# A change to a kernel

A Trainium2 kernel in raw Bass. Each change is traced through the code before it is run; then its result is given, and at the end why.

## The inputs

From the reference program:

~~~python
D_MODEL = 1024
BATCH = 1
SEQ = 256
DEPTH = 1
SSD_EXPAND = 2
SSD_D_INNER = SSD_EXPAND * D_MODEL
SSD_HEAD_DIM = 64
SSD_HEADS = SSD_D_INNER // SSD_HEAD_DIM
SSD_GROUPS = 4
SSD_HEADS_PER_GROUP = SSD_HEADS // SSD_GROUPS
SSD_STATE = 128
SSD_CONV = 4
SSD_CHUNK = 128
SSD_CONV_CH = SSD_D_INNER + 2 * SSD_GROUPS * SSD_STATE
SSD_DT_MIN = 0.001
SSD_DT_MAX = 0.1
DA_HEAD_DIM = 64
DA_HEADS = D_MODEL // (2 * DA_HEAD_DIM)
DA_V_DIM = 2 * DA_HEAD_DIM
DA_WIDTH = DA_HEADS * 2 * DA_HEAD_DIM
Q_BLOCK = 128
N_BRANCH = 2
D_FF = 2816
EPS = 1e-6
IN_SIZES = [SSD_D_INNER, SSD_CONV_CH, SSD_HEADS, DA_WIDTH, DA_WIDTH, DA_WIDTH, N_BRANCH * D_MODEL]
D_IN_PROJ = sum(IN_SIZES)
IN_SPLITS = np.cumsum(IN_SIZES)[:-1].tolist()
ROPE_THETA = 10000.0
BLOCK = 128
HEAD_DIM = 64
SWA_HEADS = 8
SWA_KV_HEADS = 2
SWA_GROUP = SWA_HEADS // SWA_KV_HEADS
WINDOW = 128
MLA_HEADS = 8
MLA_NOPE_DIM = 64
MLA_ROPE_DIM = 32
MLA_V_DIM = 64
MLA_QK_DIM = MLA_NOPE_DIM + MLA_ROPE_DIM
def setup_inputs(seed=0):
    out = dict(first_inputs(seed))
    for name, value in second_inputs(seed + 1).items():
        if name != "x":
            out[name + "_2"] = value
    return out
def setup_inputs(seed=0):
    import zlib
    import numpy as np
    out = dict(_drawn_inputs(seed))
    spreads = {}
    factors = {'gate_b': 8.0,
     'ssd_conv_b': 3.617,
     'ffn2_post_g': 3.24,
     'mix_norm_g_2': 8.0,
     'swa_sinks_2': 61.656,
     'q_norm_g_2': 8.0,
     'kv_norm_g_2': 8.0,
     'ffn_norm_g_2': 5.275,
     'final_norm_g_2': 8.237}
    for name, (base, spread) in spreads.items():
        noise = np.random.default_rng([zlib.crc32(name.encode()), seed]).standard_normal(out[name].shape)
        drawn = base * np.exp(spread * noise) if base else spread * noise
        out[name] = __import__('jax').numpy.asarray(drawn.astype(out[name].dtype))
    for name, factor in factors.items():
        out[name] = (out[name] * factor).astype(out[name].dtype)
    return out
~~~

## The kernel

This version passes the check below. Parts that the changes do not touch are left out, as marked.

~~~python
import math
from contextlib import ExitStack
import numpy as np
import concourse.bass as bass
from concourse import mybir
ALU = mybir.AluOpType
ACT = mybir.ActivationFunctionType
AX = mybir.AxisListType
F32 = mybir.dt.float32
F32R = mybir.dt.float32r
BF16 = mybir.dt.bfloat16
P = 128
D = 1024
KD = D // P
NT = 2
# ... lines 16 to 31 left out
RING = 5
UNIT = 2048
# ... lines 34 to 63 left out
U_END = U_FFN3 + len(FF)
# ... lines 65 to 94 left out
    m for m, (k, _, h) in enumerate(XZ) if k == "z" and h == 0)})
# ... lines 96 to 110 left out
N_COLS = _n
ROW = dict(dt_bias=0, a_log=32, skip=64, sinks=96)
N_ROWS = ROW["sinks"] + SWA_HEADS
def tables():
# ... lines 115 to 118 left out
    cols = dict(
# ... lines 120 to 124 left out
    for name, dim in (("a", HD), ("b", ROPE)):
        inv = np.float32(10000.0) ** (-np.arange(0, dim, 2, dtype=np.float32) / np.float32(dim))
        ang = (np.arange(TOK, dtype=np.float32)[:, None] * inv[None, :].astype(np.float32)).astype(np.float32)
        for f, fn in (("cos", np.cos), ("sin", np.sin)):
            t = fn(ang.astype(np.float64)).astype(np.float32)
            cols[f"{f}_{name}"] = t.reshape(NT, P, dim // 2).transpose(1, 0, 2).reshape(P, -1)
    at, n = {}, 0
    for k, v in cols.items():
        at[k] = (n, n + v.shape[1])
        n += v.shape[1]
    return np.concatenate([np.asarray(v, np.float32) for v in cols.values()], 1), at, n
TABLES, T_AT, N_TABLES = tables()
LAST = [slice(0, 384), slice(384, 768), slice(768, 1024)]
# ... lines 138 to 140 left out
        self.eng, self.sem, self.n = eng, sem, 0
# ... lines 142 to 150 left out
def program(nc, w, out):
    with ExitStack() as ctx:
        def sb(name, shape, dt=F32):
            return ctx.enter_context(nc.sbuf_tensor(name, shape, dt))
        def sem(name):
            return ctx.enter_context(nc.semaphore(name))
        WL = sb("WL", [P, RING, UNIT], F32R)
        RAW = nc.alloc_sbuf_tensor_at("RAW", [P, RING, UNIT], F32, offset=nc.sbuf_base - 4 * RING * UNIT)
        WH = sb("WH", [P, RING, UNIT], F32R)
        H = sb("H", [P, NT, D])
        XN = sb("XN", [P, NT, D])
        XT = sb("XT", [P, KD, 2, TOK], F32R)
# ... lines 163 to 172 left out
        COLS = sb("COLS", [P, N_COLS])
# ... lines 174 to 183 left out
        ACC = ctx.enter_context(nc.psum_tensor("ACC", [P, 4, 512], F32))
        PS = [ACC[:, i, :] for i in range(4)]
# ... lines 186 to 189 left out
        SUBLN = COLS[:, GC["subln"]:GC["subln"] + 1]
# ... lines 191 to 221 left out
            n = 10 * (q % 3)
            return [SM[:, n + 2 * k:n + 2 * k + 2] for k in range(5)]
        GPRE = SCR[:, 2048:3072]
        BC = XN[:].rearrange("p t c -> p (t c)")
        SQT = GAIN[:, 0:1024].rearrange("p (j t) -> p j t", j=4)
# ... lines 227 to 238 stand in the diff
        gain_loaded, gpre_loaded, tile_half = map(sem, ("gain_loaded", "pre_gain_loaded", "first_tile_of_pair"))
        chunk_half = sem("chunk_half")
        act_steps, dve_steps, pool_steps = sem("act_steps"), sem("dve_steps"), sem("pool_steps")
        rstd_ok, xn_ok, xn_turned, xt_hi, xt_lo = map(sem, ("rstd_ok", "xn_ok", "xn_turned", "xt_hi", "xt_lo"))
        ident_loaded = sem("ident_loaded")
# ... lines 244 to 281 left out
        def half_of(n):
            return slice((n % 2) * 512, (n % 2 + 1) * 512)
        def beside(r):
            return 2 if r in (2, 4, 6, 8) else 1
        def score_bank(q):
            return 7 if q < SWA_HEADS and q % 2 else 4
        def g2_bank(n, t):
            return (2, 0, 2, 0)[n] + t
        def x_turned_at(t, k):
            if t == 0 and k < 4:
                return PS[(6, 7, 2, 3)[k]][:, 0:P]
            return PS[{(0, 1): 0, (1, 0): 1, (1, 1): 6}[t, k // 4]][:, k % 4 * P:(k % 4 + 1) * P]
        def gate_unit(n):
            return U_GATE + 2 * n - 2 if n else U_GATE0
        def gate_bank(n, t):
            return ((4, 0), (4, 5), (6, 7), (4, 5))[n][t]
        def in2_bank(n, t):
            return ((4, 5), (0, 1), (4, 5))[n][t]
        def z_bank(n, t):
# ... lines 301 to 309 left out
        def _(sp):
            def load(c, src, wide, at=0, total=None):
# ... lines 312 to 314 left out
                if c >= RING:
                    sp.wait_ge(w_used, c - RING + 1)
                sp.dma_start(RAW[:, s, 0:rows * total].rearrange("p (k c) -> p k c", c=total)[:, :, at:at + wide],
                             src.rearrange("(k p) c -> p k c", p=P)).then_inc(raw[s], 16)
            def half_load(c, h, src, ranges):
                at, total = 0, sum(n for _, n in ranges)
# ... lines 321 to 326 left out
            def ffn_loads(u0, gate, up, down):
                for n, (kind, j) in enumerate(FF):
# ... lines 329 to 336 left out
                    if u0 == U_FFN1 and n == 6:
                        sp.dma_start(TAB[:, P:], w["tables"][:, P:]).then_inc(tab_loaded, 16)
                        sp.dma_start(COLS[:, KD:], w["cols"][:, KD:]).then_inc(loaded, 16)
                        sp.dma_start(ROWS[:], w["rows"].partition_broadcast(P)).then_inc(loaded, 16)
# ... lines 341 to 347 left out
                for j in range(n):
                    load(u0 + j, src[256 * j:256 * (j + 1), :], D)
            x_in, x_out = (a.rearrange("o (t p) d -> p (o t) d", p=P) for a in (w["x"], out))
            sp.dma_start(H[:, 0, 0:512], x_in[:, 0, 0:512]).then_inc(x_loaded[0][0], 16)
# ... lines 352 to 358 stand in the diff
                    sp.dma_start(part[:, :, n * 256:(n + 1) * 256],
                                 src[512 + 256 * h:768 + 256 * h, 0:256].rearrange("(k p) c -> p k c", p=P)
                                 ).then_inc(second_loaded[h], 16)
            ffn_loads(U_FFN1, w["ffn1_w_gate"], w["ffn1_w_up"], w["ffn1_w_down"])
# ... lines 363 to 387 left out
            sp.wait_ge(out_ok, 1)
            sp.dma_start(x_out[:, 0, :], XN[:, 0, :]).then_inc(stored, 16)
            sp.wait_ge(out_ok, 2)
            sp.dma_start(x_out[:, 1, BY_ACT:], XN[:, 1, BY_ACT:]).then_inc(stored, 16)
            sp.wait_ge(stored, 48)
        @block.scalar
        def _(act):
            own = Steps(act, act_steps)
            splits = iter(range(U_END))
            def split_hi():
                c = next(splits, None)
# ... lines 399 to 402 left out
                nc.scalar.activation(WH[:, s, 0:n], RAW[:, s, 0:n], ACT.Copy).then_inc(w_hi, 1)
# ... lines 404 to 410 left out
            def h_rstd(n, t):
                if n:
                    act.wait_ge(h_done, NT * (n - 1) + t + 1)
                else:
                    for part in x_loaded[t]:
                        act.wait_ge(part, 16)
                own.wait() if own.n else None
                junk = JUNK if n in (0, 2, 4) else XN[:, t, :]
                own.link(nc.scalar.activation(junk, H[:, t, :], ACT.Square, accum_out=SS[:, t:t + 1]))
                own.link(nc.scalar.activation(RS[:, t:t + 1], SS[:, t:t + 1], ACT.Ln, scale=1.0 / D, bias=EPS))
                nc.scalar.activation(RS[:, t:t + 1], RS[:, t:t + 1], ACT.Exp, scale=-0.5).then_inc(rstd_ok, 1)
            def xn_hi(n, t):
                for q in range(2):
                    act.wait_ge(xn_turned, 4 * n + 2 * t + q + 1)
                    nc.scalar.activation(XTH[:, 4 * q:4 * q + 4, t * P:(t + 1) * P],
                                         PS[6 + q][:].rearrange("p (k c) -> p k c", k=4), ACT.Copy).then_inc(xt_hi, 1)
            def chunk_tile(a, b, t):
                act.wait_ge(w_used, b + 1) if t else act.wait_ge(chunk_half, CHUNK[a] + 1)
            def ffn(f, u0):
                n0 = FF_STEPS * f
                def low_parts(j, n):
# ... lines 432 to 434 left out
                    bank = 2 - 2 * n
                    nc.scalar.activation(LOW[n], TOP[:, bank:bank + 2, TOK:2 * TOK], ACT.Copy).then_inc(low_kept, 1)
# ... lines 437 to 439 left out
                def hidden_hi(j):
                    act.wait_ge(hidden_ok, (FF_STEPS - 1) * f + j)
                    if j == FF_STEPS - 1:
                        nc.scalar.activation(LASTH, US.rearrange("p (k c) -> p k c", k=4), ACT.Copy).then_inc(hT_hi, 1)
                    else:
                        nc.scalar.activation(KTH[:, half_of(j)], US, ACT.Copy).then_inc(hT_hi, 1)
# ... lines 446 to 453 left out
                nc.scalar.activation(KTH[:, half_of(0)], PS[3], ACT.Copy).then_inc(hT_hi, 1)
# ... lines 455 to 509 left out
            def kt_hi(n, prev_unit, scale=1.0):
                act.wait_ge(k_turned, n + 1)
                act.wait_ge(w_used, prev_unit)
                nc.scalar.activation(KTH[:, half_of(n)], PS[7][:], ACT.Copy, scale=scale).then_inc(k_hi, 1)
# ... lines 514 to 526 left out
                        split_hi()
                    elif j == 3:
                        split_hi()
            def x_hi(t, q):
                act.wait_ge(xn_turned, 2 * q + t + 1)
# ... lines 532 to 569 stand in the diff
            split_hi()
            nc.scalar.preload_act_table(ACT.Silu)
            ffn(0, U_FFN1)
            boundary(0, U_FFN1 + len(FF) - 1, True)
            def z_silu(n, a, b):
# ... lines 575 to 577 left out
            for m, (kind, n, h) in enumerate(XZ):
                c = U_XZ + m
                if kind == "x":
                    if n == 6:
                        act.wait_ge(cums, 1)
                        nc.scalar.activation(CUMT[:], PS[3][0:2 * SSD_HEADS, P:2 * P], ACT.Copy).then_inc(cum_kept, 1)
# ... lines 584 to 586 left out
                    for f in range(2):
                        j = 2 * n + f
                        tap = GC["conv_w"] + 3 * XBC_TILES + j
                        ins = nc.scalar.activation(CONV[:, f * TOK:(f + 1) * TOK],
                                                   PS[n % 2][:, f * TOK:(f + 1) * TOK], ACT.Identity,
                                                   scale=COLS[:, tap:tap + 1],
                                                   bias=COLS[:, GC["conv_b"] + j:GC["conv_b"] + j + 1])
# ... lines 594 to 609 left out
                else:
                    split_hi()
                    act.wait_ge(w_used, c + 1)
                    nc.scalar.activation(DT_LOW, PS[7][0:SSD_HEADS, TOK:2 * TOK], ACT.Copy).then_inc(dt_low, 1)
# ... lines 614 to 624 left out
            def qkv(u):
                n = u - U_QKV
                split_hi()
                if n == 13:
                    for t in range(NT):
                        chunk_tile(U_GATE0, U_GATE0 + 1, t)
                        nc.scalar.activation(BUF1[:, t, 0:512], PS[gate_bank(0, t)][:], ACT.Copy).then_inc(gate0_kept, 1)
                elif n == 12:
                    pass
                elif n < 8:
                    act.wait_ge(w_used, u + 1)
                    nc.scalar.activation(QK[:, 2 * (n % 4):2 * (n % 4) + 2, n // 4, :],
                                         PS[q_bank(n)][:].rearrange("p (f t) -> p f t", f=2),
                                         ACT.Copy).then_inc(qkv_kept, 1)
                elif n % 2:
                    for t in range(NT):
                        chunk_tile(u - 1, u, t)
                        nc.scalar.activation(V[:, t, (n - 9) * 256:(n - 7) * 256], PS[v_bank(n // 2 - 4, t)][:],
                                             ACT.Copy).then_inc(qkv_kept, 1)
            qkv(U_QKV)
            u = U_QKV + 1
            for r in range(9):
# ... lines 647 to 655 left out
                if r:
                    n = r - 1
                    if n % 2 == 0:
                        act.wait_ge(ssd_st, n + 1)
                        nc.scalar.activation(STATE, PS[6][:], ACT.Copy).then_inc(state_ok, 1)
# ... lines 661 to 669 left out
            for h in range(9):
                if h:
                    act.wait_ge(p_turned, h)
                    nc.scalar.activation(PT, PS[6][:, 0:384], ACT.Copy).then_inc(p_kept, 1)
                if h < 8:
# ... lines 675 to 679 left out
                    for m in range(2):
                        for i, ks in enumerate((slice(0, P), slice(P, 3 * P))):
# ... lines 682 to 717 left out
            def heads_hi(p):
# ... lines 719 to 723 left out
                nc.scalar.activation(KTH[:, (p % 4) * TOK:(p % 4 + 1) * TOK], PS[6][:, 0:TOK], ACT.Copy).then_inc(o2_hi, 1)
# ... lines 725 to 730 left out
            def uq_keep(n):
                act.wait_ge(w_used, U_UQ + n + 1)
                for t in range(NT):
                    nc.scalar.activation(QM[:, t, 4 * n:4 * n + 4, :].rearrange("p h c -> p (h c)"),
                                         PS[2 - 2 * n + t][:, 0:384], ACT.Copy).then_inc(q_kept, 1)
            def swa_keep(r):
                act.wait_ge(swa_turned, r + 1)
                dst = GAIN[:, r * 512:(r + 1) * 512]
                nc.scalar.activation(dst, PS[(6, 7, 6)[r]][:], ACT.Copy).then_inc(swa_kept, 1)
# ... lines 740 to 744 left out
            def kv_keep(t):
                act.wait_ge(w_used, U_UKV + 1) if t else act.wait_ge(kv_half, 1)
                for h in range(2):
                    nc.scalar.activation(V[:, t, h * 512:(h + 1) * 512], PS[2 * t + h][:], ACT.Copy).then_inc(kv_kept, 1)
            for q in range(6):
                if q % 2:
                    for t in range(NT):
                        chunk_tile(U_IN2 + q - 1, U_IN2 + q, t)
                        nc.scalar.activation(PROJ[:, t, q // 2 * 512:q // 2 * 512 + IN2_W[q // 2]],
                                             PS[in2_bank(q // 2, t)][:, 0:IN2_W[q // 2]], ACT.Copy).then_inc(proj_kept, 1)
# ... lines 755 to 791 left out
            def mla_keep(r):
                act.wait_ge(mla_turned, r + 1)
                nc.scalar.activation(QK[0:MLA_QK, r, :, :], PS[7][0:MLA_QK, :].rearrange("p (a t) -> p a t", a=2),
                                     ACT.Copy).then_inc(mla_kept, 1)
            for q in range(18):
# ... lines 797 to 822 left out
                if 1 <= q <= 16:
# ... lines 824 to 826 left out
                    nc.scalar.activation(PT2[(q - 1) % 2], PS[5][:, 0:384], ACT.Copy).then_inc(p2_kept, 1)
# ... lines 828 to 833 left out
            for p, a in enumerate(LAST):
                act.wait_ge(last_half, p + 1)
                own.wait()
                own.link(nc.scalar.activation(JUNK[:, a], H[:, 1, a], ACT.Square, accum_out=SS[:, 1 + p:2 + p]))
# ... lines 838 to 844 left out
            nc.scalar.activation(XN[:, 1, 0:BY_ACT], XN[:, 1, 0:BY_ACT], ACT.Copy, scale=RS[:, 1:2]).then_inc(out_act, 1)
            act.wait_ge(out_act, 1)
            act.dma_start(out.rearrange("o (t p) d -> p (o t) d", p=P)[:, 1, 0:BY_ACT],
                          XN[:, 1, 0:BY_ACT]).then_inc(stored, 16)
        @block.gpsimd
        def _(pool):
            def gain(name, n=1):
# ... lines 852 to 857 stand in the diff
            pool.wait_ge(h_done, NT)
            gain("ssd_norm_g", 2)
            pool.dma_start(XDT[:, 0:256], w["lam"].partition_broadcast(P)).then_inc(lam_loaded, 16)
            pool.wait_ge(loaded, 32)
# ... lines 862 to 915 left out
        def _(dve):
            own = Steps(dve, dve_steps)
            tt, ts, stt = nc.vector.tensor_tensor, nc.vector.tensor_scalar, nc.vector.scalar_tensor_tensor
            splits = iter(range(U_END))
            def split_lo():
                c = next(splits, None)
# ... lines 922 to 924 left out
                dve.wait_ge(w_hi, c + 1)
                tt(WL[:, s, 0:n], RAW[:, s, 0:n], WH[:, s, 0:n].bitcast(F32), ALU.subtract).then_inc(w_lo, 1)
            def split_beside(m):
                c = next(splits)
                dve.wait_ge(w_hi, c + 1)
                for h in range(2):
                    a = slice(h * UNIT // 2, (h + 1) * UNIT // 2)
                    if U_IN2 + 2 == c:
                        a = slice(h * WIDTH[c] // 2, (h + 1) * WIDTH[c] // 2)
                    ins = tt(WL[:, slot(c), a], RAW[:, slot(c), a], WH[:, slot(c), a].bitcast(F32), ALU.subtract)
                    ins.then_inc(w_lo if h else beside_lo, 1)
            def xn(n, t):
# ... lines 937 to 941 left out
                for q in range(2):
                    a = slice(q * 512, (q + 1) * 512)
                    if n in (1, 3):
                        ins = stt(XN[:, t, a], H[:, t, a], RS[:, t:t + 1], GPRE[:, a], ALU.mult, ALU.mult)
                    else:
                        ins = tt(XN[:, t, a], H[:, t, a], GPRE[:, a], ALU.mult)
                    ins.then_inc(xn_ok, 1)
            def xn_lo(n, t):
                for q in range(2):
                    dve.wait_ge(xt_hi, 4 * n + 2 * t + q + 1)
                    a = (slice(None), slice(4 * q, 4 * q + 4), slice(t * P, (t + 1) * P))
                    tt(XTL[a], PS[6 + q][:].rearrange("p (k c) -> p k c", k=4), XTH[a].bitcast(F32),
                       ALU.subtract).then_inc(xt_lo, 1)
            def ffn(f, u0):
# ... lines 956 to 958 left out
                def sums(j, n, dst):
                    dve.wait_ge(low_kept, 2 * ((FF_STEPS - 1) * f + j - 1) + n + 1)
                    bank = 2 - 2 * n
                    tt(by_block(dst), TOP[:, bank:bank + 2, 0:TOK], LOW[n], ALU.add).then_inc((gate_sum, up_sum)[n], 1)
# ... lines 963 to 965 left out
                def hidden_lo(j):
                    dve.wait_ge(hT_hi, n0 + j + 1)
                    if j == FF_STEPS - 1:
                        tt(LASTL, US.rearrange("p (k c) -> p k c", k=4), LASTH.bitcast(F32),
                           ALU.subtract).then_inc(hT_lo, 1)
                    else:
                        tt(KTL[:, half_of(j)], US, KTH[:, half_of(j)].bitcast(F32), ALU.subtract).then_inc(hT_lo, 1)
# ... lines 973 to 978 left out
                tt(KTL[:, half_of(0)], PS[3], KTH[:, half_of(0)].bitcast(F32), ALU.subtract).then_inc(hT_lo, 1)
# ... lines 980 to 1008 left out
            def residual(m, t):
                dve.wait_ge(y_rs, NT * post_no[m] + t + 1)
                own.wait()
                stt(H[:, t, :], TB, RS[:, 8 + t:9 + t], H[:, t, :],
                    ALU.mult, ALU.add).then_inc(h_done, 1)
            def residual_normed(m, t):
# ... lines 1015 to 1017 left out
                for q in range(2):
                    a = slice(q * 512, (q + 1) * 512)
                    ins = stt(H[:, t, a], TB[:, a], RS[:, 8 + t:9 + t], H[:, t, a], ALU.mult, ALU.add)
# ... lines 1021 to 1025 left out
                    tt(XN[:, t, a], H[:, t, a], GPRE[:, a], ALU.mult).then_inc(xn_ok, 1)
            def add_h(m, unit, t):
                dve.wait_ge(tile_half, HALF[unit - 1]) if t == 0 else dve.wait_ge(w_used, unit + 1)
                for h in range(2):
                    s = H[:, t, h * 512:(h + 1) * 512]
# ... lines 1031 to 1065 left out
            def kt_lo(n, scale=None):
                dve.wait_ge(k_hi, n + 1)
                if scale is None:
                    ins = tt(KTL[:, half_of(n)], PS[7][:], KTH[:, half_of(n)].bitcast(F32), ALU.subtract)
                else:
                    ins = stt(KTL[:, half_of(n)], PS[7][:], scale, KTH[:, half_of(n)].bitcast(F32), ALU.mult, ALU.subtract)
                ins.then_inc(k_lo, 1)
            def chunk_tile(a, b, t):
                dve.wait_ge(w_used, b + 1) if t else dve.wait_ge(chunk_half, CHUNK[a] + 1)
            def products(n0, u0, n, scale=None, turned=False):
                for j in range(n):
                    if j or not turned:
                        kt_lo(n0 + j, scale)
                    if n0 == 8:
                        if 0 < j < n - 1:
                            split_lo()
                    elif j != 2:
                        split_lo()
# ... lines 1084 to 1095 stand in the diff
                for k in range(4):
                    dve.wait_ge(x_first, k + 1) if k < 3 else dve.wait_ge(xt_hi, 1)
                    ins = stt(XTL[:, k, 0:P], x_turned_at(0, k), COLS[:, k:k + 1], XTH[:, k, 0:P].bitcast(F32),
                              ALU.mult, ALU.subtract)
                    ins.then_inc(x_first_lo, 1) if k < 3 else ins.then_inc(xt_lo, 1)
                    a = slice(k * 512, (k + 1) * 512)
# ... lines 1102 to 1119 stand in the diff
            dve.wait_ge(loaded, 32)
            dve.wait_ge(tab_loaded, 16)
            own.link(ts(SUBLN, SUBLN, 1.0 - LAM_INIT, None, ALU.mult))
            boundary(0, U_FFN1 + len(FF) - 1, 1)
            def x_keep(m):
# ... lines 1125 to 1144 left out
            def decay_rates():
# ... lines 1146 to 1159 left out
                own.link(tt(SM[:, 38:39], SM[:, 37:38], SM[:, 36:37], ALU.subtract))
# ... lines 1161 to 1163 left out
            for m, (kind, n, h) in enumerate(XZ):
# ... lines 1165 to 1168 left out
                if kind == "x":
                    dve.wait_ge(conv_1, n + 1)
                    for back in (1, 2, 3):
                        for f in range(2):
                            j = GC["conv_w"] + (CONV_K - 1 - back) * XBC_TILES + 2 * n + f
                            dst = CONV[:, f * TOK + back:(f + 1) * TOK]
                            ins = stt(dst, PS[n % 2][:, f * TOK:(f + 1) * TOK - back], COLS[:, j:j + 1], dst,
# ... lines 1176 to 1198 left out
            for r in range(9):
                if r < 8:
                    g, c = divmod(r, 2)
                    xs = BUF1[:, c, g * GW:(g + 1) * GW]
                    hs = slice(c * 32 + g * HPG, c * 32 + (g + 1) * HPG)
# ... lines 1204 to 1285 left out
            def first_merge(gates, b, signal):
                t, cols = b // 2, slice((b % 2) * 512, (b % 2 + 1) * 512)
                tt(V[:, t, cols], PS[b][:], gates[:, t, cols], ALU.mult).then_inc(signal, 1)
# ... lines 1289 to 1315 left out
            for n in range(4):
# ... lines 1317 to 1320 left out
                cols = slice(n * 512, (n + 1) * 512)
# ... lines 1322 to 1361 left out
            def latent_lo(name, banks, first, last):
                for j, (bank, k) in enumerate(banks):
                    dve.wait_ge(lat_hi, first if j < 2 else last)
                    ins = stt(KTL[:, j * TOK:(j + 1) * TOK], PS[bank][:, k * TOK:(k + 1) * TOK],
                              COLS[:, GC[name] + j:GC[name] + j + 1], KTH[:, j * TOK:(j + 1) * TOK].bitcast(F32),
                              ALU.mult, ALU.subtract)
# ... lines 1368 to 1420 left out
            def heads_lo(p):
                dve.wait_ge(o2_hi, p + 1)
                a = slice((p % 4) * TOK, (p % 4 + 1) * TOK)
                tt(KTL[:, a], PS[6][:, 0:TOK], KTH[:, a].bitcast(F32), ALU.subtract).then_inc(o2_lo, 1)
# ... lines 1425 to 1454 left out
            stt(XN[:, 0, :], H[:, 0, :], RS[:, 0:1], GAIN[:, 0:D], ALU.mult, ALU.mult).then_inc(out_ok, 1)
            dve.wait_ge(w_used, U_END - 1)
            for p, a in enumerate(LAST):
                own.inc(tt(H[:, 1, a], ACC[:, 2:4, :].rearrange("p b c -> p (b c)")[:, a], H[:, 1, a], ALU.add))
            for p, a in enumerate(LAST):
                dve.wait_ge(w_used, U_END) if p == 2 else dve.wait_ge(end_half, p + 1)
                own.wait()
                tt(H[:, 1, a], PS[4 + p][:, 0:a.stop - a.start], H[:, 1, a], ALU.add).then_inc(last_half, 1)
            for p, a in enumerate(LAST):
                dve.wait_ge(last_half, p + 1)
                tt(XN[:, 1, a], H[:, 1, a], GAIN[:, a], ALU.mult).then_inc(out_gained, 1)
# ... lines 1466 to 1469 left out
        def _(pe):
            mm = nc.tensor.matmul
            def turn_normed(n, t, q):
                pe.wait_ge(xn_ok, 4 * (n - 1) + 2 * t + q + 1)
                if t:
                    pe.wait_ge(xt_lo, 4 * n + q + 1)
                for k in range(4):
                    j = 4 * q + k
# ... lines 1478 to 1488 stand in the diff
                turn_normed(n, 0, 1)
            def norm(n, c, beside=None):
                pe.wait_ge(w_lo, c + 1)
                pe.wait_ge(xt_hi, 4 * n + 1)
                ps = PS[4][:, 0:chunk_width(c)]
                for k in range(4):
                    mm(ps, x_hi(k, 0), w_part(WH, c, k), start=k == 0, stop=False)
                    mm(ps, x_hi(k, 0), w_part(WL, c, k), start=False, stop=False)
                pe.wait_ge(xt_lo, 4 * n + 1)
                for k in range(4):
                    mm(ps, x_lo(k, 0), w_part(WH, c, k), start=False, stop=False)
                pe.wait_ge(w_lo, c + 2)
                pe.wait_ge(xt_lo, 4 * n + 2)
                if beside:
                    half(c + 1, 1, 0, 4).then_inc(chunk_half, 1)
# ... lines 1504 to 1506 left out
                    pe.wait_ge(w_lo, c + 3)
                    beside(1)
                else:
# ... lines 1510 to 1512 left out
                    half(c + 1, 1, 0, 4, range(ks, 4)).then_inc(chunk_half, 1)
                turn_normed(n, 1, 1)
                pe.wait_ge(xt_lo, 4 * n + 3)
                half(c, 0, 1, 5).then_inc(w_used, 1)
                pe.wait_ge(xt_lo, 4 * n + 4)
# ... lines 1518 to 1520 left out
            def w_part(part, c, k):
                n = chunk_width(c)
                return part[:, slot(c), k * n:(k + 1) * n]
# ... lines 1524 to 1527 left out
            def half(c, h, t, bank, ks=range(4)):
                for k in ks:
                    ins = parts(PS[bank][:, 0:chunk_width(c)], x_hi(4 * h + k, t), x_lo(4 * h + k, t),
                                w_part(WH, c, k), w_part(WL, c, k), h == 0 and k == 0, h == 1 and k == 3)
                return ins
            def first_half(c, banks, free=None):
                pe.wait_ge(w_lo, c + 1)
# ... lines 1535 to 1539 left out
            def second_half(c, banks):
                pe.wait_ge(w_lo, c + 1)
                half(c, 1, 0, banks[0]).then_inc(chunk_half, 1)
                half(c, 1, 1, banks[1]).then_inc(w_used, 1)
            def parts(ps, stat_hi, stat_lo, mov_hi, mov_lo, first, last):
                mm(ps, stat_hi, mov_hi, start=first, stop=False)
                mm(ps, stat_hi, mov_lo, start=False, stop=False)
                return mm(ps, stat_lo, mov_hi, start=False, stop=last)
            def channels(c, bank, between=None):
                s = slot(c)
                pe.wait_ge(w_lo, c + 1)
                for f in range(2):
                    if f and between:
                        between()
                    for k in range(KD):
                        ws = slice(k * 256 + f * P, k * 256 + (f + 1) * P)
                        ins = parts(PS[bank][:, f * TOK:(f + 1) * TOK], WH[:, s, ws], WL[:, s, ws],
                                    XTH[:, k, :], XTL[:, k, :], k == 0, k == KD - 1)
                ins.then_inc(w_used, 1)
            def step_sizes(c):
                pe.wait_ge(w_lo, c + 1)
                blocks = [slice(k * SSD_HEADS, (k + 1) * SSD_HEADS) for k in range(KD)]
                for k, ws in enumerate(blocks):
                    mm(PS[7][0:SSD_HEADS, :], WH[:, slot(c), ws], XT[:, k, :, :].rearrange("p u t -> p (u t)"), start=k == 0,
                       stop=False)
                for k, ws in enumerate(blocks):
                    ins = mm(PS[7][0:SSD_HEADS, TOK:2 * TOK], WL[:, slot(c), ws], XTH[:, k, :], start=False,
                             stop=k == KD - 1)
# ... lines 1568 to 1574 left out
            def rows_part(c, order, first, last, banks=0, half=0):
                s = slot(c)
                for k, t in order:
                    a = slice(half * 512 + k * TOK + t * P, half * 512 + k * TOK + (t + 1) * P)
                    hi, lo = (LASTH[:, 2 * k + t], LASTL[:, 2 * k + t]) if half == 2 else (KTH[:, a], KTL[:, a])
                    for h in range(2):
                        ws = slice(k * D + h * 512, k * D + (h + 1) * 512)
                        ins = parts(PS[banks + 2 * t + h][:], hi, lo, WH[:, s, ws], WL[:, s, ws],
                                    first and k == 0, last and k == 1)
                return ins
            def rows(c, first, last, banks=0, half=0, by_tile=None, tile_free=None):
                pe.wait_ge(w_lo, c + 1)
                if by_tile or tile_free:
                    for t in range(NT):
                        if tile_free:
                            tile_free(t)
                        ins = rows_part(c, [(0, t), (1, t)], first, last, banks, half)
                        if by_tile and t == 0:
                            ins.then_inc(by_tile, 1)
                else:
                    ins = rows_part(c, [(k, t) for k in range(2) for t in range(NT)], first, last, banks, half)
                ins.then_inc(w_used, 1)
            def ffn(f, u0, then=None):
                n0 = FF_STEPS * f
                def block(c, b, bank):
                    pe.wait_ge(w_lo, c + 1)
                    blocks = [slice(k * 256 + b * P, k * 256 + (b + 1) * P) for k in range(KD)]
                    for k, ws in enumerate(blocks):
                        mm(PS[bank], WH[:, slot(c), ws], XT[:, k, :, :].rearrange("p u t -> p (u t)"), start=k == 0,
                           stop=False)
                    for k, ws in enumerate(blocks):
                        ins = mm(PS[bank][:, TOK:2 * TOK], WL[:, slot(c), ws], XTH[:, k, :], start=False, stop=k == KD - 1)
# ... lines 1607 to 1640 left out
                for t in range(NT):
                    for n in range(3):
                        c = u0 + FF_AT["d", s + n]
                        pe.wait_ge(w_lo, c + 1)
                        pe.wait_ge(hT_lo, n0 + s + n + 1)
                        half_at = 2 if n == 2 else (s + n) % 2
                        if t and n == 2 and f == 2:
                            for p, a in enumerate(LAST):
                                for k in range(2):
                                    ws = slice(k * D + a.start, k * D + a.stop)
                                    ins = parts(PS[4 + p][:, 0:a.stop - a.start], LASTH[:, 2 * k + 1], LASTL[:, 2 * k + 1],
                                                WH[:, slot(c), ws], WL[:, slot(c), ws], k == 0, k == 1)
# ... lines 1653 to 1670 left out
            def pair_rows(u, i, t, half, first, last, then=None):
                c = u + i
                pe.wait_ge(w_lo, c + 1)
                s = slot(c)
                for k in range(2):
                    a = slice(half * 512 + (2 * i + k) * P, half * 512 + (2 * i + k + 1) * P)
                    if k and then:
                        then()
                    for h in range(2):
                        ws = slice(k * D + h * 512, k * D + (h + 1) * 512)
                        ins = parts(PS[2 * t + h][:], KTH[:, a], KTL[:, a], WH[:, s, ws], WL[:, s, ws],
                                    first and i == 0 and k == 0, last and i == 1 and k == 1)
# ... lines 1683 to 1701 left out
            def turn_rows(n, src, k0):
                if n:
                    pe.wait_ge(k_lo, n)
                for k in range(2):
                    for t in range(NT):
                        ins = nc.tensor.transpose(PS[7][:, k * TOK + t * P:k * TOK + (t + 1) * P],
                                                  src[:, t, (k0 + k) * P:(k0 + k + 1) * P], IDENT)
# ... lines 1709 to 1733 stand in the diff
            pe.wait_ge(zeros_ok, 1)
# ... lines 1735 to 1741 stand in the diff
            def turn_x(n):
                pe.wait_ge(conv_silu, n + 1)
                if n >= 2:
                    pe.wait_ge(x_kept, n - 1)
                for f in range(2):
# ... lines 1747 to 1837 left out
            for h in range(9):
                if h == 8:
                    pe.wait_ge(s_ready, 8)
                    pe.wait_ge(w_lo, gate_unit(1) + 1)
# ... lines 1842 to 1905 left out
            def up_queries(n):
                c = U_UQ + n
                pe.wait_ge(w_lo, c + 1)
# ... lines 1909 to 1927 left out
            def g2_piece(n, h, t):
                c = U_G2[n] + h
                pe.wait_ge(w_lo, c + 1)
# ... lines 1931 to 1933 left out
                elif h:
                    ins.then_inc(chunk_half, 1)
            def kv_piece(t):
                c = U_UKV
                pe.wait_ge(w_lo, c + 1)
# ... lines 1939 to 1945 left out
            def mla_piece(n, t, first_out=False):
                c = U_OMLA + n
                pe.wait_ge(w_lo, c + 1)
# ... lines 1949 to 2021 left out
            def cover(q):
# ... lines 2023 to 2047 left out
                elif q in (11, 12):
# ... lines 2049 to 2051 left out
                    for i in range(2):
                        pe.wait_ge(w_lo, U_OSWA + i + 1)
# ... lines 2054 to 2063 left out
                else:
                    pe.wait_ge(o2_lo, 6)
                    pe.wait_ge(acc_read, 8)
                    pe.wait_ge(w_lo, U_OMLA + 1)
# ... lines 2068 to 2105 left out
def kernel(**inputs):
# ... lines 2107 to 2111 left out
    cols = [tiles(v[k][0]) for k in ("ffn1_pre_g", "q_norm_g_2", "kv_norm_g_2", "da_subln_g", "ssd_conv_b")]
# ... lines 2113 to 2129 left out
~~~

## The check

Each version is built for the chip and then run in the instruction-level simulator with its race detector on. The run must end, and the outputs must be finite and agree with the reference within bounds. A version can fail by a data race, a semaphore race, a deadlock, NaN or inf, wrong values, a read of memory that it has not written, or a refusal by the build. The simulator fills memory that was never written with NaN and refuses most reads of bytes that still belong to an earlier tile. The race detector takes semaphore waits and drains, with what follows from them, as order. Queue order serves between TensorE's matmuls and transposes, except in the row-tile case below; on another engine it does not order a compute instruction's write after an earlier compute instruction's read, whatever the distance. It also counts as data races, when nothing orders them, two engines on one PSUM bank and 32-partition quadrant, reads included; two matmuls from different row tiles of one tiling mode into one bank and quadrant; and two Pool instructions in which different Q7 cores both read or both write the same 16 partitions, the cores being counted from each operand's start partition. A wait on an engine's compute instruction covers its earlier compute instructions. Most reads of SBUF or PSUM bytes last written under another tensor's name are refused, padding included.

## Change 1, to the kernel above

~~~diff
--- before.py
+++ after.py
@@ -227,12 +227,13 @@
         SKT = GAIN[:, 1024:1536].rearrange("p (j t) -> p j t", j=2)
         raw = [sem(f"weights_loaded{i}") for i in range(RING)]
         w_hi, w_lo, w_used = sem("weights_hi"), sem("weights_lo"), sem("weights_used")
-        x_loaded = [[sem("x_loaded0_first"), sem("x_loaded0_second")], [sem("x_loaded1")]]
+        x_loaded = [[sem(f"x_loaded{t}_{part}") for part in ("first", "second")] for t in range(NT)]
         first_loaded = [sem(f"first_unit_loaded{k}") for k in range(4)]
         second_loaded = [sem(f"second_unit_loaded{h}") for h in range(2)]
         cols_loaded, zeros_ok = sem("norm_columns_loaded"), sem("zeros_ok")
         second_hi, second_lo, x_first = sem("second_unit_hi"), sem("second_unit_lo"), sem("first_rows_hi")
-        x_first_lo = sem("first_rows_lo")
+        x_first_lo, x_first_turned = sem("first_rows_lo"), sem("first_rows_turned")
+        x_block_hi, x_block_lo = sem("other_rows_blocks_hi"), sem("other_rows_blocks_lo")
         loaded, tab_loaded, stored = sem("loaded"), sem("tables_loaded"), sem("stored")
         lam_loaded = sem("lam_loaded")
         first_hi, first_lo = sem("first_unit_hi"), sem("first_unit_lo")
@@ -352,7 +353,9 @@
             for k in range(4):
                 sp.dma_start(RAW[:, 0, k * 512:k * 512 + 256],
                              w["ffn1_w_gate"][k * P:(k + 1) * P, 0:256]).then_inc(first_loaded[k], 16)
-            sp.dma_start(H[:, 1, :], x_in[:, 1, :]).then_inc(x_loaded[1][0], 16)
+            sp.dma_start(H[:, 1, 0:512], x_in[:, 1, 0:512]).then_inc(x_loaded[1][0], 16)
+            sp.dma_start(H[:, 0, 512:1024], x_in[:, 0, 512:1024]).then_inc(x_loaded[0][1], 16)
+            sp.dma_start(H[:, 1, 512:1024], x_in[:, 1, 512:1024]).then_inc(x_loaded[1][1], 16)
             for h in range(2):
                 part = RAW[:, 1, h * 1024:(h + 1) * 1024].rearrange("p (k c) -> p k c", c=512)
                 for n, src in enumerate((w["ffn1_w_gate"], w["ffn1_w_up"])):
@@ -532,38 +535,36 @@
                 for k in range(4 * q, 4 * q + 4):
                     ins = nc.scalar.activation(XTH[:, k, t * P:(t + 1) * P], x_turned_at(t, k), ACT.Copy,
                                                scale=COLS[:, k:k + 1])
-                ins.then_inc(xt_hi, 1)
+                    ins.then_inc(x_block_hi, 1) if k % 4 < 3 else ins.then_inc(xt_hi, 1)
             def first_hi_parts():
                 next(splits)
                 act.wait_ge(cols_loaded, 16)
-                act.wait_ge(xn_turned, 1)
                 for k in range(4):
+                    act.wait_ge(x_first_turned, k + 1) if k < 3 else act.wait_ge(xn_turned, 1)
                     ins = nc.scalar.activation(XTH[:, k, 0:P], x_turned_at(0, k), ACT.Copy, scale=COLS[:, k:k + 1])
                     ins.then_inc(x_first, 1) if k < 3 else ins.then_inc(xt_hi, 1)
                     act.wait_ge(first_loaded[k], 32)
                     a = slice(k * 512, (k + 1) * 512)
                     ins = nc.scalar.activation(WH[:, 0, a], RAW[:, 0, a], ACT.Copy)
                     ins.then_inc(first_hi, 1) if k < 3 else ins.then_inc(w_hi, 1)
-            def second_unit_hi():
-                next(splits)
-                for h in range(2):
-                    act.wait_ge(second_loaded[h], 32)
-                    a = slice(h * 1024, (h + 1) * 1024)
-                    nc.scalar.activation(WH[:, 1, a], RAW[:, 1, a], ACT.Copy).then_inc(w_hi if h else second_hi, 1)
+            def second_unit_hi(h):
+                if h:
+                    next(splits)
+                act.wait_ge(second_loaded[h], 32)
+                for k in range(2 * h, 2 * h + 2):
+                    a = slice(k * 512, (k + 1) * 512)
+                    nc.scalar.activation(WH[:, 1, a], RAW[:, 1, a], ACT.Copy).then_inc(w_hi if k == 3 else second_hi, 1)
             act.dma_start(IDENT, w["tables"][:, 0:P]).then_inc(ident_loaded, 16)
             for k in range(4):
-                if k == 1:
-                    act.dma_start(COLS[:, 0:KD], w["cols"][:, 0:KD]).then_inc(cols_loaded, 16)
                 act.dma_start(RAW[:, 0, k * 512 + 256:(k + 1) * 512],
                               w["ffn1_w_up"][k * P:(k + 1) * P, 0:256]).then_inc(first_loaded[k], 16)
-            act.dma_start(H[:, 0, 512:1024],
-                          w["x"].rearrange("o (t p) d -> p (o t) d", p=P)[:, 0, 512:1024]).then_inc(x_loaded[0][1], 16)
             ln_exp()
             first_hi_parts()
             x_hi(1, 0)
             x_hi(0, 1)
-            second_unit_hi()
+            second_unit_hi(0)
             x_hi(1, 1)
+            second_unit_hi(1)
             split_hi()
             h_rstd(0, 0)
             h_rstd(0, 1)
@@ -852,6 +853,7 @@
                 pool.dma_start(GAIN[:, 0:n * D], w[name].partition_broadcast(P)).then_inc(gain_loaded, 16)
             def pre_gain(name):
                 pool.dma_start(GPRE, w[name].partition_broadcast(P)).then_inc(gpre_loaded, 16)
+            pool.dma_start(COLS[:, 0:KD], w["cols"][:, 0:KD]).then_inc(cols_loaded, 16)
             pool.wait_ge(hT_hi, 2)
             gain("ffn1_post_g")
             pre_gain("mix_pre_g")
@@ -1084,12 +1086,13 @@
                         if j == 1:
                             split_lo()
             def x_lo(t, q):
-                dve.wait_ge(xt_hi, 2 * q + t + 1)
                 for k in range(4 * q, 4 * q + 4):
+                    n = 2 * q + t
+                    dve.wait_ge(x_block_hi, 3 * n - 2 + k % 4) if k % 4 < 3 else dve.wait_ge(xt_hi, n + 1)
                     a = XTH[:, k, t * P:(t + 1) * P]
                     ins = stt(XTL[:, k, t * P:(t + 1) * P], x_turned_at(t, k), COLS[:, k:k + 1], a.bitcast(F32),
                               ALU.mult, ALU.subtract)
-                ins.then_inc(xt_lo, 1)
+                    ins.then_inc(x_block_lo, 1) if k % 4 < 3 else ins.then_inc(xt_lo, 1)
             def first_lo_parts():
                 next(splits)
                 dve.wait_ge(cols_loaded, 16)
@@ -1102,18 +1105,21 @@
                     dve.wait_ge(first_hi, k + 1) if k < 3 else dve.wait_ge(w_hi, 1)
                     ins = tt(WL[:, 0, a], RAW[:, 0, a], WH[:, 0, a].bitcast(F32), ALU.subtract)
                     ins.then_inc(first_lo, 1) if k < 3 else ins.then_inc(w_lo, 1)
-            def second_unit_lo():
-                next(splits)
-                for h in range(2):
-                    dve.wait_ge(w_hi, 2) if h else dve.wait_ge(second_hi, 1)
-                    a = slice(h * 1024, (h + 1) * 1024)
-                    tt(WL[:, 1, a], RAW[:, 1, a], WH[:, 1, a].bitcast(F32), ALU.subtract).then_inc(w_lo if h else second_lo, 1)
+            def second_unit_lo(h):
+                if h:
+                    next(splits)
+                for k in range(2 * h, 2 * h + 2):
+                    dve.wait_ge(w_hi, 2) if k == 3 else dve.wait_ge(second_hi, k + 1)
+                    a = slice(k * 512, (k + 1) * 512)
+                    tt(WL[:, 1, a], RAW[:, 1, a], WH[:, 1, a].bitcast(F32),
+                       ALU.subtract).then_inc(w_lo if k == 3 else second_lo, 1)
             nc.vector.memset(XN[:, 0, 0:TOK], 0.0).then_inc(zeros_ok, 1)
             first_lo_parts()
             x_lo(1, 0)
             x_lo(0, 1)
-            second_unit_lo()
+            second_unit_lo(0)
             x_lo(1, 1)
+            second_unit_lo(1)
             split_lo()
             split_lo()
             ffn(0, U_FFN1)
@@ -1478,11 +1484,13 @@
                     ins = nc.tensor.transpose(PS[6 + q][:, k * P:(k + 1) * P], XN[:, t, j * P:(j + 1) * P], IDENT)
                 ins.then_inc(xn_turned, 1)
             def turn_input(t, q):
-                pe.wait_ge(x_loaded[t][-1 if t else q], 16)
+                pe.wait_ge(x_loaded[t][q], 16)
                 if t and q:
                     pe.wait_ge(xt_lo, 1)
                 for k in range(4 * q, 4 * q + 4):
                     ins = nc.tensor.transpose(x_turned_at(t, k), H[:, t, k * P:(k + 1) * P], IDENT)
+                    if not (t or q) and k < 3:
+                        ins.then_inc(x_first_turned, 1)
                 ins.then_inc(xn_turned, 1)
             def first_tile(n):
                 turn_normed(n, 0, 0)
@@ -1709,25 +1717,26 @@
                 ins.then_inc(k_turned, 1)
             def first_norm(c):
                 for k in range(4):
-                    if k < 3:
-                        pe.wait_ge(first_lo, k + 1)
-                        pe.wait_ge(x_first_lo, k + 1)
-                    else:
-                        pe.wait_ge(w_lo, c + 1)
-                        pe.wait_ge(xt_lo, 1)
+                    pe.wait_ge(x_first_lo, k + 1) if k < 3 else pe.wait_ge(xt_lo, 1)
+                    pe.wait_ge(first_lo, k + 1) if k < 3 else pe.wait_ge(w_lo, c + 1)
                     half(c, 0, 0, 4, (k,))
-                    if k in (1, 2):
-                        turn_input(2 - k, k - 1)
-                turn_input(1, 1)
-                pe.wait_ge(xt_lo, 2)
-                half(c, 0, 1, 5).then_inc(w_used, 1)
-                pe.wait_ge(second_lo, 1)
-                pe.wait_ge(xt_lo, 3)
-                half(c + 1, 1, 0, 4, (0, 1))
-                pe.wait_ge(w_lo, c + 2)
-                half(c + 1, 1, 0, 4, (2, 3)).then_inc(chunk_half, 1)
-                pe.wait_ge(xt_lo, 4)
-                half(c + 1, 1, 1, 5).then_inc(w_used, 1)
+                    if k in (0, 2):
+                        turn_input(1 - k // 2, k // 2)
+                for k in range(4):
+                    pe.wait_ge(x_block_lo, k + 1) if k < 3 else pe.wait_ge(xt_lo, 2)
+                    ins = half(c, 0, 1, 5, (k,))
+                    if k == 1:
+                        turn_input(1, 1)
+                ins.then_inc(w_used, 1)
+                for h in range(2):
+                    for t in range(NT):
+                        for k in (2 * h, 2 * h + 1):
+                            if t == 0:
+                                pe.wait_ge(second_lo, k + 1) if k < 3 else pe.wait_ge(w_lo, c + 2)
+                            pe.wait_ge(x_block_lo, 3 * t + k + 4) if k < 3 else pe.wait_ge(xt_lo, 3 + t)
+                            ins = half(c + 1, 1, t, 4 + t, (k,))
+                        if h:
+                            ins.then_inc(w_used if t else chunk_half, 1)
             def idle_products(n):
                 for _ in range(n):
                     mm(PS[5][:, 0:TOK], XN[:, 0, 0:P], XN[:, 0, 0:TOK], start=True, stop=True)
@@ -1735,7 +1744,7 @@
             idle_products(3)
             pe.wait_ge(ident_loaded, 16)
             turn_input(0, 0)
-            idle_products(2)
+            idle_products(1)
             first_norm(U_FFN1)
             ffn(0, U_FFN1, then=lambda: first_tile(1))
             norm(1, U_XZ, lambda h: half(U_XZ + 2, 0, 0, z_bank(1, 0), range(2 * h, 2 * h + 2)))
~~~

### Trace

1. Hunks in the diff's order.
- Semaphores: `x_loaded` becomes two per tile; `x_first_turned`, `x_block_hi` and `x_block_lo` are added.
- SP: tile 1 loads as two halves of `H`; tile 0's second half moves here from ACT.
- ACT: `x_hi` increments `x_block_hi` on three blocks of four; `first_hi_parts` waits per block; `second_unit_hi(h)` is called twice, in 512-column pieces of `WH[:, 1]`; the `COLS` and `H` DMAs leave this queue.
- Pool: the DMA of `COLS[:, 0:KD]` is added.
- DVE: `x_lo` waits and increments per block; `second_unit_lo(h)` is split likewise.
- PE `turn_input`: indexes `x_loaded[t][q]`, increments `x_first_turned`.
- PE `first_norm`: per-block waits, transposes placed after k = 0, k = 2, and inside the tile-1 loop.
- PE start: one fewer idle product.

2. Loads. Does every `x_loaded` semaphore have one producer of 16? `[0][0]` comes from the first SP DMA, `[1][0]`, `[0][1]` and `[1][1]` from the three printed SP DMAs. `turn_input(t, q)` reads blocks 4q to 4q+3, which are columns 512q to 512q+511, exactly what `[t][q]` covers. `h_rstd` iterates `for part in x_loaded[t]`, so it waits for both halves. `cols_loaded` still has one DMA of 16, now issued from Pool before its wait on `hT_hi`; ACT and DVE both wait for 16 before using `COLS[:, k:k + 1]`. The later DMA covers `COLS[:, KD:]`, disjoint columns. This closes.

3. Rows of tile 0, first half. PE transposes k = 0..3 go to banks 6, 7, 2 and 3. The loop increments `x_first_turned` to 1, 2, 3, and the final `ins.then_inc(xn_turned, 1)` belongs to k = 3, so no instruction carries two increments. Can ACT read a bank that PE is writing? ACT at k = 0 reads bank 6 after count 1, while PE goes on to banks 7, 2 and 3. DVE reads bank 6 after `x_first` reaches 1, when ACT has finished there and has gone on to bank 7. The four separate banks make the per-block handoff sound here.

4. The remaining transposes by bank. `x_turned_at` gives `{(0, 1): 0, (1, 0): 1, (1, 1): 6}` with `k % 4 * P` as the column offset, so all four blocks of each such group share one bank. PE order is (0,0), (1,0) after k = 0, (0,1) after k = 2, then (1,1), so `xn_turned` reads 1, 2, 3, 4, matching `2 * q + t + 1`. Bank 6 is rewritten by (1,1) behind `pe.wait_ge(xt_lo, 1)`, which DVE raises after its last first-tile block, itself after ACT's. No PE write meets a read here.

5. Counts of `x_block_hi`. ACT calls `x_hi(1, 0)`, `x_hi(0, 1)`, `x_hi(1, 1)`, three increments each: 1–3, 4–6, 7–9. DVE with n = 2q + t waits for `3 * n - 2 + k % 4`: n = 1 gives 1, 2, 3 and then `xt_hi` 2; n = 2 gives 4, 5, 6 and 3; n = 3 gives 7, 8, 9 and 4. The numbers match the data they guard.

6. Now the banks under those waits. For n = 1 ACT issues four activations, each reading 128 columns of `PS[1]` over 128 partitions. The first increments `x_block_hi` to 1. DVE then passes `dve.wait_ge(x_block_hi, 3 * n - 2 + k % 4)` with value 1 and issues `stt(..., x_turned_at(1, 0), ...)`, a read of `PS[1]` columns 0:128. ACT's next activation reads `PS[1]` columns 128:256. Does anything order the two? ACT's k = 1 instruction has no wait: `x_hi` waits only once, on `xn_turned`. DVE waits for block 0 alone. Removed with the hunk is `dve.wait_ge(xt_hi, 2 * q + t + 1)`, which stood before the loop and held DVE until all four ACT reads were done. So the ACT read of block 1 and the DVE read of block 0 are unordered on bank 1, in all four quadrants. The Trainium skill's PSUM page states that ScalarE read against VectorE read on one bank and quadrant collides, even at disjoint columns, and the check counts reads. The suspicion holds.

7. The same pattern recurs for `(0, 1)` in bank 0, values 4 to 6, and for `(1, 1)` in bank 6, values 7 to 9. Only k % 4 = 3 is safe, being behind `xt_hi` after the group's last ACT read.

8. Could a stall come before that? PE needs `x_block_lo` 1, 2, 3 then `xt_lo` 2 for tile 1; these come from `x_lo(1, 0)`, which depends on `turn_input(1, 0)`, issued after k = 0. DVE's k = 1 block of the first tile depends on ACT, not on PE's later work. `turn_input(1, 1)` is issued after `x_block_lo` 2. For the second unit PE waits for `3 * t + k + 4`: 4, 5 (t = 0), 7, 8 (t = 1), then 6 and `xt_lo` 3, then 9 and `xt_lo` 4. The 7 comes from `x_lo(1, 1)`, after `second_unit_lo(0)`, which needs only `second_hi` 1 and 2 from `second_unit_hi(0)`. No cycle appears.

9. Second unit counts. ACT raises `second_hi` at k = 0, 1, 2 and `w_hi` at k = 3; DVE waits for 1, 2, 3 and `w_hi` 2, raising `second_lo` to 3 and then `w_lo` to 2. `next(splits)` runs once, at h = 1, before the following ordinary split. PE accumulates on banks 4 and 5 with start only at h = 0, k = 0 and stop at h = 1, k = 3. The arithmetic is intact.

10. Weighing. Loads, counts, accumulation and progress hold. The fault is step 6: on the first group in bank 1, DVE is released while ACT still has three reads of that bank to run, with nothing between them. No schedule supplies an order, since no semaphore links those instructions. A race detector run is forecast to report a PSUM bank conflict between ScalarE and VectorE early in the run, ahead of any value comparison.

Verdict before the run: it fails with a data race (chance of passing: 4 in 100).

### Result

The version failed with a data race.

~~~text
PsumBankConflict: PSUM bank conflict (core 0): DVE READ(ACC) and the earlier Activation READ(ACC) both use PSUM bank 1, partitions 0-31, and nothing orders them: the earlier instruction is Activation instruction #17 and engine DVE is only synchronized with Activation instructions through #14.
Prior Instruction I-474 : ACT Activation out=[dt.float32r@XT_set+1664:[[4096, 128], [1, 128]]] in=[dt.float32@ACC_set+896:[[2048, 128], [1, 128]], 0, dt.float32@COLS_set+3:[[134, 128], [1, 1]], 0] func=ActivationFunctionType.Copy  update:S[xt_hi]++1
Current Instruction I-2158 : DVE TensorScalarPtr wait:S[other_rows_blocks_hi]>=1 out=[dt.float32r@XT_set+384:[[4096, 128], [1, 128]]] in=[dt.float32@ACC_set+512:[[2048, 128], [1, 128]], dt.float32@COLS_set:[[134, 128], [1, 1]], dt.float32@XT_set+128:[[4096, 128], [1, 128]]] op0=AluOpType.mult reverse0=False op1=AluOpType.subtract reverse1=False apply_transpose=False is_tensor_scalar_addr=False is_scalar_tensor_tensor=True is_tensor_tensor_scan=False negate_second_output=False  update:S[other_rows_blocks_lo]++1
~~~

## Trying a fix

Step 6 found it: the DVE read at `ACC_set+512`, released by `other_rows_blocks_hi` >= 1, meets Activation #17 at +896, block 3 of bank 1; DVE is synchronized through #14. `x_lo` must wait for its group's `xt_hi`; this also cures step 7's banks 0 and 6.

~~~diff
--- before.py
+++ after.py
@@ -1087,7 +1087,6 @@
                             split_lo()
             def x_lo(t, q):
+                dve.wait_ge(xt_hi, 2 * q + t + 1)
                 for k in range(4 * q, 4 * q + 4):
-                    n = 2 * q + t
-                    dve.wait_ge(x_block_hi, 3 * n - 2 + k % 4) if k % 4 < 3 else dve.wait_ge(xt_hi, n + 1)
                     a = XTH[:, k, t * P:(t + 1) * P]
                     ins = stt(XTL[:, k, t * P:(t + 1) * P], x_turned_at(t, k), COLS[:, k:k + 1], a.bitcast(F32),
~~~

Each `xt_hi` increment sits on its group's fourth ACT read, so DVE enters banks 1, 0 and 6 only after ACT has left them. `x_hi` waits on no DVE block of its own group, so no cycle forms. `x_block_lo` still releases PE block by block; `x_block_hi` merely loses its waiter. The remaining risk is a second fault behind the first, in the moved loads or the reordered products, but their printed counts agree. Chance of passing: 88 in 100.

The patched version passed the check.

The pass confirms that waiting on `xt_hi` before `x_lo`'s loop cures the fault: in the shared banks DVE starts after ACT's last read. The patched version was not run on a chip. It gives up the block-by-block handoff from ACT to DVE in `x_lo` and keeps the one from DVE to PE. `x_hi` still increments `x_block_hi`, which has no printed waiter now and could go. The other hunks were not tested alone.

## Why change 1 failed

The deciding rule is stated in the check: two engines on one PSUM bank and 32-partition quadrant need an order, reads included. Before the change, the single wait on `xt_hi` ahead of the loop in `x_lo` supplied it. The PSUM page says that a ScalarE read against a VectorE read there raises `PSUM_COLLISION` and mostly returns wrong data, disjoint columns included, so overlapping reads on the chip would be expected to return wrong data; this version was not run there.

The trace in hindsight. Step 6 decided it: the per-block wait, the one `xn_turned` wait in `x_hi`, and the shared bank. Step 6 names block 1 as ACT's unordered read and the message names block 3, which step 10's "three reads of that bank" covers. For step 8, the pass shows that PE's waits for the second unit do not stall in the patched version. It does not test the stall question for DVE's per-block waits in `x_lo`, which the patch removed. The message names bank 1 alone, so step 7's recurrence in banks 0 and 6 was not reported.

To carry over. When a per-group signal between two engines is made per-block, check that the blocks released share no PSUM bank and 32-partition quadrant with those the producer still accesses, unless something else orders the two engines there, since their accesses collide on one bank and quadrant, reads included.
